# A change to a kernel

A Trainium2 kernel in Tile. Each change is traced through the code before it is run; then its result is given, and at the end why.

## The inputs

From the reference program:

~~~python
D_MODEL = 2048
BATCH = 1
SEQ = 256
DEPTH = 2
HEAD_DIM = 128
ROPE_THETA = 10000.0
LN_EPS = 1e-5
Q_BLOCK = 128
NSA_HEADS = D_MODEL // (2 * HEAD_DIM)
NSA_KV_HEADS = 2
CMP_BLOCK = 32
CMP_STRIDE = 16
SEL_BLOCK = 64
N_SELECT = 16
NSA_WINDOW = 512
NSA_Q_BLOCK = 64
SWA_HEADS = D_MODEL // (2 * HEAD_DIM)
SWA_KV_HEADS = 2
SWA_WINDOW = 128
DIL_HEADS = D_MODEL // HEAD_DIM
DIL_PATTERNS = ((128, 1), (512, 4), (2048, 16))
D_FF = 4 * D_MODEL
DN_ALPHA = (2 * DEPTH) ** 0.25
DN_BETA = (8 * DEPTH) ** -0.25
N_EVEN = (DEPTH + 1) // 2
N_ODD = DEPTH // 2
NSA_Q = NSA_HEADS * HEAD_DIM
NSA_KV = NSA_KV_HEADS * HEAD_DIM
SWA_Q = SWA_HEADS * HEAD_DIM
SWA_KV = SWA_KV_HEADS * HEAD_DIM
EVEN_WIDTHS = (NSA_Q, 3 * NSA_KV, 3 * NSA_KV, 3 * NSA_HEADS, SWA_Q, SWA_KV, SWA_KV)
EVEN_IN = sum(EVEN_WIDTHS)
EVEN_OUT = NSA_Q + SWA_Q
DIL_QKV = 3 * DIL_HEADS * HEAD_DIM
ODD_IN = len(DIL_PATTERNS) * DIL_QKV
ODD_OUT = DIL_HEADS * HEAD_DIM
~~~

The reference program's inputs, by name, type and shape:

~~~text
x: float32 [1, 256, 2048]
positions: int32 [1, 256]
e_w_in: float32 [1, 2048, 4120]
e_w_o: float32 [1, 2048, 2048]
nsa_pe_k: float32 [1, 32, 128]
nsa_pe_v: float32 [1, 32, 128]
nsa_ck_w1: float32 [1, 4096, 128]
nsa_ck_w2: float32 [1, 128, 128]
nsa_cv_w1: float32 [1, 4096, 128]
nsa_cv_w2: float32 [1, 128, 128]
swa_sinks: float32 [1, 8]
o_w_in: float32 [1, 2048, 18432]
o_w_o: float32 [1, 2048, 2048]
ln1_g: float32 [2, 2048]
ln1_b: float32 [2, 2048]
mlp_w1: float32 [2, 2048, 8192]
mlp_w2: float32 [2, 8192, 2048]
ln2_g: float32 [2, 2048]
ln2_b: float32 [2, 2048]
~~~

## The kernel

This version passes the check below.

~~~python
import math
from collections import deque
from contextlib import ExitStack
from fractions import Fraction
import numpy as np
import concourse.bass as bass
import concourse.tile as tile
from concourse import mybir
from concourse._compat import with_exitstack
F32 = mybir.dt.float32
F32R = mybir.dt.float32r
I32 = mybir.dt.int32
AF = mybir.ActivationFunctionType
OP = mybir.AluOpType
AX = mybir.AxisListType
D, T, DH, FF = 2048, 256, 128, 8192
ALPHA = 4.0 ** 0.25
SCALE = DH ** -0.5
EPS = 1e-5
NEG = -1e38
BIG = 3e38
MAGIC = 12582912.0
CM_A = 0
CM_B = 384
CM_C = 640
CM_V = 672
CM_0 = 674
CM_1 = CM_0 + 512
CM_2 = CM_1 + 128
CM_I = CM_2 + 128
CM_F = CM_I + 128
CM_S = CM_F + 1
CM_N = CM_S + 1
RAW_BUFS = 6
W_BUFS = 3
def shape_constants():
    c = np.zeros((128, CM_N), np.float32)
    q = np.arange(128)[:, None]
    neg = np.float32(NEG)
    def mask(ok):
        return np.where(ok, np.float32(0), neg)
    k1, k2 = np.arange(128)[None, :], np.arange(256)[None, :]
    c[:, CM_A:CM_A + 128] = mask(k1 <= q)
    c[:, CM_A + 128:CM_A + 384] = mask(k2 <= q + 128)
    c[:, CM_B:CM_B + 256] = mask((k2 <= q + 128) & (q + 128 - k2 < 128))
    n = np.arange(16)[None, :]
    for t in range(2):
        c[:, CM_C + 16 * t:CM_C + 16 * t + 16] = mask((16 * n + 31 <= q + 128 * t) & (n < 15))
        c[:, CM_V + t] = (q[:, 0] + 128 * t >= 31)
    pos = np.arange(256)
    tt = 4 * (pos % 64) + pos // 64
    for t in range(2):
        tq = tt[128 * t:128 * t + 128][:, None]
        c[:, CM_0 + 256 * t:CM_0 + 256 * t + 256] = mask((tt[None, :] <= tq) & (tq - tt[None, :] < 129))
    tq, tk = tt[:128][:, None], tt[None, :128]
    c[:, CM_1:CM_1 + 128] = mask((tq % 4 == tk % 4) & (tk <= tq))
    c[:, CM_2:CM_2 + 128] = mask((tq % 16 == tk % 16) & (tk <= tq))
    c[:, CM_I:CM_I + 128] = np.eye(128)
    inv = (10000.0 ** (-np.arange(0, 128, 2) / 128)).astype(np.float32)
    c[:, CM_F] = np.concatenate([inv, inv])
    c[:, CM_S] = np.where(np.arange(128) < 64, 2 * np.pi, -2 * np.pi)
    return c
def turn_pieces(n):
    pi = Fraction(31415926535897932384626433832795028841971693993751058209749445923078164, 10 ** 70)
    rest, out = 1 / (2 * pi), []
    for _ in range(n):
        m, e = math.frexp(float(rest))
        p = math.ldexp(round(math.ldexp(m, 12)), e - 12)
        out.append(p)
        rest -= Fraction(p)
    return out
@with_exitstack
def tile_hybrid_trunk(ctx: ExitStack, tc: tile.TileContext, x, positions, e_w_in, e_w_o, nsa_pe_k, nsa_pe_v,
                      nsa_ck_w1, nsa_ck_w2, nsa_cv_w1, nsa_cv_w2, swa_sinks, o_w_in, o_w_o,
                      ln1_g, ln1_b, mlp_w1, mlp_w2, ln2_g, ln2_b, consts, out):
    nc = tc.nc
    pe, act, dve, pool = nc.tensor, nc.scalar, nc.vector, nc.gpsimd
    cp = ctx.enter_context(tc.tile_pool(name="cp", bufs=1))
    big = ctx.enter_context(tc.tile_pool(name="big", bufs=1))
    wp = ctx.enter_context(tc.tile_pool(name="wp", bufs=W_BUFS))
    ap = ctx.enter_context(tc.tile_pool(name="ap", bufs=2))
    ps = ctx.enter_context(tc.tile_pool(name="ps", bufs=6, space=bass.MemoryType.PSUM))
    pm = ctx.enter_context(tc.tile_pool(name="pm", bufs=2, space=bass.MemoryType.PSUM))
    cst = cp.tile([128, CM_N], F32, name="cst")
    nc.scalar.dma_start(cst, consts)
    ident = cst[:, CM_I:CM_I + 128]
    later = deque()
    def tick(n):
        while n > 0 and later:
            try:
                next(later[0])
                n -= 1
            except StopIteration:
                later.popleft()
    def drain():
        while later:
            tick(1)
    def bank(name):
        return pm.tile([128, 512], F32, name=name, tag="m")
    def hi_lo(hi, lo, src):
        act.copy(hi, src)
        dve.tensor_tensor(lo, src, hi.bitcast(F32), op=OP.subtract)
    def pair():
        return big.tile([128, 16, 2, T], F32R, name="xc")
    def hpair():
        return big.tile([128, 16, 2, T], F32R, name="hc")
    def transposed(xc, src, c, t, n=4):
        tp = bank("tp").rearrange("p (j q) -> p j q", j=4)
        for j in range(n):
            pe.transpose(tp[:, j], src[:, (c + j) * 128:(c + j + 1) * 128], ident)
        ts = slice(t * 128, t * 128 + 128)
        hi_lo(xc[:, c:c + n, 0, ts], xc[:, c:c + n, 1, ts], tp[:, :n])
    def w_chunks(w, row0, segs, order=range(16), before=None, ticks=1):
        n = sum(b for _, b in segs)
        ck = 4 if n <= 256 else 2
        order = list(order)
        for i in range(0, 16, ck):
            if before is not None:
                before(order[i:i + ck])
            r0 = row0 + order[i] * 128
            raw = wp.tile([128, ck, n], F32, name="raw", bufs=RAW_BUFS)
            o = 0
            for c0, b in segs:
                nc.sync.dma_start(raw[:, :, o:o + b], w[r0:r0 + ck * 128, c0:c0 + b]
                                  .rearrange("(a p) n -> p a n", p=128))
                o += b
            wh = wp.tile([128, ck, n], F32R, name="wh")
            wl = wp.tile([128, ck, n], F32R, name="wl")
            hi_lo(wh, wl, raw)
            for k in range(ck):
                yield order[i + k], i + k == 0, i + k == 15, wh[:, k], wl[:, k]
            tick(ticks)
    def gemm_tok(xc, w, row0, segs, **kw):
        n = sum(b for _, b in segs)
        acc = [ps.tile([128, 512], F32, name="acc")[:, :n] for _ in range(2)]
        for kt, first, last, wh, wl in w_chunks(w, row0, segs, **kw):
            for t in range(2):
                a, b = xc[:, kt, 0, t * 128:(t + 1) * 128], xc[:, kt, 1, t * 128:(t + 1) * 128]
                pe.matmul(acc[t], lhsT=a, rhs=wh, start=first, stop=False)
                pe.matmul(acc[t], lhsT=a, rhs=wl, start=False, stop=False)
                pe.matmul(acc[t], lhsT=b, rhs=wh, start=False, stop=last)
        return acc
    def gemm_feat(xc, w, row0, col0, n, **kw):
        acc = [ps.tile([128, 512], F32, name="acc") for _ in range(n // 128)]
        for kt, first, last, wh, wl in w_chunks(w, row0, [(col0, n)], **kw):
            for f in range(n // 128):
                fs = slice(f * 128, (f + 1) * 128)
                if not last:
                    pe.matmul(acc[f], lhsT=wh[:, fs], rhs=xc[:, kt], start=first, stop=False)
                pe.matmul(acc[f][:, 0:T], lhsT=wl[:, fs], rhs=xc[:, kt, 0], start=False, stop=False)
                if last:
                    pe.matmul(acc[f], lhsT=wh[:, fs], rhs=xc[:, kt], start=False, stop=True)
        return acc
    def join(dst, acc):
        act.copy(dst, acc[:, T:2 * T])
        dve.tensor_tensor(dst, acc[:, 0:T], dst, op=OP.add)
    xnat = big.tile([128, 2, D], F32, name="xnat", tag="hc")
    for c in range(4):
        for t in range(2):
            nc.sync.dma_start(xnat[:, t, c * 512:(c + 1) * 512], x[0, t * 128:(t + 1) * 128, c * 512:(c + 1) * 512])
    xr = big.tile([128, 2, D], F32, name="xr")
    xp = x[0].rearrange("(v b) c -> b v c", b=4)
    sk = cp.tile([128, 8], F32, name="sk")
    nsk = cp.tile([128, 8], F32, name="nsk")
    half = cp.tile([128, 1], F32, name="half")
    neghalf = cp.tile([128, 1], F32, name="neghalf")
    cosT = cp.tile([128, 2, T], F32, name="cosT")
    sinT = cp.tile([128, 2, T], F32, name="sinT")
    def side_loads():
        pool.dma_start(sk, swa_sinks.to_broadcast([128, 8]))
        for b in range(4):
            pool.dma_start(xr[(b % 2) * 64:(b % 2) * 64 + 64, b // 2, :], xp[b])
        dve.memset(half, math.pi / 2)
        dve.memset(neghalf, -0.5)
        dve.tensor_scalar(nsk, sk, -1.0, None, op0=OP.mult)
        yield
    def tables():
        posi = big.tile([128, T], I32, name="posi", tag="sgb")
        pool.dma_start(posi, positions.to_broadcast([128, T]))
        t2 = lambda nm, dt=F32: ap.tile([128, T], dt, name=nm, tag="t2", bufs=T_BUFS)
        ang, al, ah, tot = t2("ang"), t2("al"), t2("ah", F32R), t2("tot")
        dve.tensor_copy(ang, posi)
        dve.tensor_scalar(ang, ang, cst[:, CM_F:CM_F + 1], None, op0=OP.mult)
        dve.tensor_copy(ah, ang)
        dve.tensor_tensor(al, ang, ah.bitcast(F32), op=OP.subtract)
        yield
        c = turn_pieces(5)
        terms = [(ah.bitcast(F32), v) for v in c] + [(al, v) for v in c[:4]]
        terms.sort(key=lambda z: abs(z[1]))
        for i, (a, v) in enumerate(terms):
            it = big.tile([128, T], I32, name="it", tag="sgb")
            dve.tensor_scalar(it, a, v, None, op0=OP.mult)
            fr = ang if i else tot
            dve.scalar_tensor_tensor(fr, a, v, it, op0=OP.mult, op1=OP.subtract)
            if i:
                dve.tensor_tensor(tot, tot, fr, op=OP.add)
            yield
        f, fa = al, ah.bitcast(F32)
        dve.tensor_scalar(ang, tot, MAGIC, MAGIC, op0=OP.add, op1=OP.subtract)
        dve.tensor_tensor(f, tot, ang, op=OP.subtract)
        dve.tensor_scalar(f, f, 0.4999999, -0.4999999, op0=OP.min, op1=OP.max)
        fa = t2("fa")
        dve.scalar_tensor_tensor(fa, f, -1.0, f, op0=OP.mult, op1=OP.max)
        act.activation(sinT[:, 0], f, AF.Sin, scale=cst[:, CM_S:CM_S + 1])
        act.activation(cosT[:, 0], fa, AF.Sin, bias=half, scale=-2 * math.pi)
        yield
        for z in (sinT, cosT):
            dve.tensor_copy(z[:, 1].rearrange("p (b v) -> p b v", b=4), z[:, 0].rearrange("p (v b) -> p b v", b=4))
        yield
    def rope(dst, perm):
        h = dst.shape[1]
        A = ap.tile([128, h, T], F32, name="ropeA", tag="t2", bufs=T_BUFS)
        B = ap.tile([128, h, T], F32, name="ropeB", tag="t2", bufs=T_BUFS)
        dve.tensor_tensor(A, dst, cosT[:, perm][:, None].to_broadcast([128, h, T]), op=OP.mult)
        for o, i in ((0, 64), (64, 0)):
            dve.tensor_tensor(B[o:o + 64], dst[i:i + 64], sinT[i:i + 64, perm][:, None].to_broadcast([64, h, T]),
                              op=OP.mult)
            if i:
                yield
        dve.tensor_tensor(dst, A, B, op=OP.add)
        yield
    def qk(n=4):
        return ap.tile([128, n, T], F32, name="qk", bufs=4)
    def vv(n=512):
        return ap.tile([128, 2, n], F32, name="vv", bufs=3)
    def feat(xc, w, col0, n, roped, perm, **kw):
        dst = qk(n // 128)
        acc = gemm_feat(xc, w, 0, col0, n, **kw)
        for f in range(n // 128):
            join(dst[:, f], acc[f])
        for f in roped:
            later.append(rope(dst[:, f:f + 2], perm))
        return dst
    def softmax_exp(s, negm, l):
        act.activation(s, s, AF.Exp, bias=negm, scale=-1.0, accum_out=l)
    def masked(dst, src, mask, init, negm):
        dve.tensor_tensor_reduce(dst, src, mask, -SCALE, init, OP.add, OP.min, negm)
    def put_o(oc, h, po, perm):
        d = (oc[:, h, 0], oc[:, h, 1])
        if perm:
            d = [z.rearrange("p (b v) -> p b v", b=4) for z in d]
            po = po.rearrange("p (v b) -> p b v", b=4)
        hi_lo(d[0], d[1], po)
    def slab():
        return big.tile([128, 8, 512], F32, name="slab", tag="sgb")
    def probs_T():
        return ap.tile([128, 4, 128], F32, name="pT", bufs=3)
    e_in = e_w_in[0]
    xc = pair()
    def first(kts):
        for t in range(2):
            transposed(xc, xnat[:, t], kts[0], t, len(kts))
    later.append(side_loads())
    later.append(tables())
    acc = gemm_tok(xc, e_in, 0, [(2048, 256), (3864, 256)], before=first)
    vS, bv = vv(256), vv(256)
    for t in range(2):
        act.copy(vS[:, t], acc[t][:, 0:256])
        act.copy(bv[:, t], acc[t][:, 256:512])
    vW = vv(256)
    gate = cp.tile([128, 2, 24], F32, name="gate")
    acc = gemm_tok(xc, e_in, 0, [(2304, 280)])
    for t in range(2):
        act.copy(vW[:, t], acc[t][:, 0:256])
        dve.tensor_scalar(gate[:, t], acc[t][:, 256:280], -80.0, None, op0=OP.max)
    def gates():
        act.activation(gate, gate, AF.Exp, scale=-1.0)
        dve.tensor_scalar(gate, gate, 1.0, None, op0=OP.add)
        dve.reciprocal(gate, gate)
        yield
    gq = gate.rearrange("p q (h b) -> p b h q", b=3)
    drain()
    kcT = cp.tile([128, 2, 16], F32, name="kcT")
    pool.memset(kcT, 0.0)
    vc = cp.tile([16, 2, 128], F32, name="vc")
    pool.memset(vc, 0.0)
    def compress(src, pe_in, w1, w2, finish):
        pen = ap.tile([32, 128], F32, name="pen", bufs=1)
        pool.dma_start(pen, pe_in)
        w2s = ap.tile([128, 128], F32, name="w2s", bufs=1)
        pool.dma_start(w2s, w2)
        tp = bank("tp")
        pe.transpose(tp[:, 0:32], pen, cst[0:32, CM_I:CM_I + 32])
        peT = ap.tile([128, 32], F32, name="peT", bufs=1)
        act.copy(peT, tp[:, 0:32])
        ph = bank("ph")
        yield
        blk = big.tile([128, 2, 16, 2, 15], F32, name="blk", tag="sgb")
        for a in range(2):
            for g in range(2):
                dve.tensor_tensor(blk[:, a, :, g], src[:, g, 16 * a:16 * a + 240].rearrange("p (n s) -> p s n", s=16),
                                  peT[:, 16 * a:16 * a + 16][:, :, None].to_broadcast([128, 16, 15]), op=OP.add)
            for j in range(16):
                if j % 8 == 0:
                    wr = wp.tile([128, 8, 128], F32, name="wr", tag="raw", bufs=RAW_BUFS)
                    r0 = (a * 16 + j) * 128
                    nc.sync.dma_start(wr, w1[r0:r0 + 1024].rearrange("(j d) o -> d j o", d=128))
                pe.matmul(ph[:, 0:30], lhsT=wr[:, j % 8], rhs=blk[:, a, j], start=a == 0 and j == 0,
                          stop=a == 1 and j == 15)
                if j % 8 == 7:
                    yield
        u = ap.tile([128, 30], F32, name="u")
        v = ap.tile([128, 30], F32, name="v")
        h = ap.tile([128, 30], F32, name="h")
        act.copy(h, ph[:, 0:30])
        dve.tensor_tensor(u, h, h, op=OP.mult)
        dve.tensor_tensor(u, u, h, op=OP.mult)
        dve.scalar_tensor_tensor(u, u, 0.044715, h, op0=OP.mult, op1=OP.add)
        act.activation(v, u, AF.Tanh, scale=math.sqrt(2.0 / math.pi))
        dve.tensor_scalar(v, v, 1.0, 0.5, op0=OP.add, op1=OP.mult)
        dve.tensor_tensor(h, v, h, op=OP.mult)
        yield
        finish(h, w2s)
        yield
    def finish_k(h, w2s):
        pk = bank("pk")
        pe.matmul(pk[:, 0:30], lhsT=w2s, rhs=h, start=True, stop=True)
        act.copy(kcT[:, :, 0:15], pk[:, 0:30].rearrange("p (g n) -> p g n", g=2))
    def finish_v(h, w2s):
        pv = bank("pv")
        for g in range(2):
            pe.matmul(pv[0:15, g * 128:(g + 1) * 128], lhsT=h[:, g * 15:(g + 1) * 15], rhs=w2s, start=True, stop=True)
        act.copy(vc[0:15], pv[0:15, 0:256].rearrange("p (g n) -> p g n", g=2))
    def swa(qT, g):
        nm = ap.tile([128, 8], F32, name="nm")
        l = ap.tile([128, 8], F32, name="l")
        S = slab()
        for h in range(4):
            sc = bank("sc")
            pe.matmul(sc[:, 0:128], lhsT=qT[:, h, 0:128], rhs=bkT[:, g, 0:128], start=True, stop=True)
            pe.matmul(sc[:, 128:384], lhsT=qT[:, h, 128:256], rhs=bkT[:, g, 0:256], start=True, stop=True)
            s = S[:, h]
            hs = nsk[:, 4 * g + h:4 * g + h + 1]
            for t, cs, cm in ((0, slice(0, 128), CM_A), (1, slice(128, 384), CM_B)):
                i = 2 * h + t
                masked(s[:, cs], sc[:, cs], cst[:, cm:cm + 128 * (t + 1)], hs, nm[:, i:i + 1])
                softmax_exp(s[:, cs], nm[:, i:i + 1], l[:, i:i + 1])
            yield
        e = ap.tile([128, 8], F32, name="e")
        dve.tensor_tensor(e.rearrange("p (h q) -> p h q", q=2), nm.rearrange("p (h q) -> p h q", q=2),
                          sk[:, 4 * g:4 * g + 4][:, :, None].to_broadcast([128, 4, 2]), op=OP.add)
        act.activation(e, e, AF.Exp)
        dve.tensor_tensor(l, l, e, op=OP.add)
        r = ap.tile([128, 8], F32, name="r")
        dve.reciprocal(r, l)
        for h in range(4):
            s = S[:, h]
            dve.tensor_scalar(s[:, 0:128], s[:, 0:128], r[:, 2 * h:2 * h + 1], None, op0=OP.mult)
            dve.tensor_scalar(s[:, 128:384], s[:, 128:384], r[:, 2 * h + 1:2 * h + 2], None, op0=OP.mult)
            tp = bank("tp").rearrange("p (j q) -> p j q", j=4)
            for j in range(3):
                pe.transpose(tp[:, j], s[:, j * 128:(j + 1) * 128], ident)
            pT = probs_T()
            act.copy(pT[:, 0:3], tp[:, 0:3])
            yield
            po = bank("po")
            pe.matmul(po[:, 0:256], lhsT=bv[:, 0, g * 128:(g + 1) * 128], rhs=pT[:, 0:2], start=True, stop=False)
            pe.matmul(po[:, 128:256], lhsT=bv[:, 1, g * 128:(g + 1) * 128], rhs=pT[:, 2], start=False, stop=True)
            put_o(oc, 8 + 4 * g + h, po[:, 0:256], True)
            yield
    def nsa(qT, g):
        gs = slice(4 * g, 4 * g + 4)
        scc = bank("scc")
        for h in range(4):
            for t in range(2):
                i = 2 * h + t
                pe.matmul(scc[:, i * 16:(i + 1) * 16], lhsT=qT[:, h, t * 128:(t + 1) * 128], rhs=kcT[:, g],
                          start=True, stop=True)
        c = ap.tile([128, 8, 16], F32, name="c")
        dve.tensor_tensor(c.rearrange("p (h q) n -> p h q n", q=2),
                          scc[:, 0:128].rearrange("p (h q n) -> p h q n", q=2, n=16),
                          cst[:, CM_C:CM_C + 32].rearrange("p (q n) -> p q n", q=2)[:, None].to_broadcast([128, 4, 2, 16]),
                          op=OP.add)
        cm = ap.tile([128, 8], F32, name="cm")
        dve.tensor_reduce(cm, c, axis=AX.X, op=OP.max)
        dve.tensor_tensor(c, c, cm[:, :, None].to_broadcast([128, 8, 16]), op=OP.subtract)
        act.activation(c, c, AF.Exp, scale=SCALE)
        yield
        cl = ap.tile([128, 8], F32, name="cl")
        dve.tensor_reduce(cl, c, axis=AX.X, op=OP.add)
        dve.reciprocal(cl, cl)
        cl2 = cl.rearrange("p (h q) -> p h q", q=2)
        dve.tensor_tensor(cl2, cl2, gq[:, 0, gs], op=OP.mult)
        dve.tensor_tensor(cl2, cl2, cst[:, CM_V:CM_V + 2][:, None].to_broadcast([128, 4, 2]), op=OP.mult)
        dve.tensor_tensor(c, c, cl[:, :, None].to_broadcast([128, 8, 16]), op=OP.mult)
        yield
        S = slab()
        L = ap.tile([128, 4, 2, 2], F32, name="nl")
        nm = ap.tile([128, 4, 2, 2], F32, name="nnm")
        for h in range(4):
            for t in range(2):
                n = 128 * (t + 1)
                sc = bank("sc")
                s = S[:, 2 * h + t]
                q = qT[:, h, t * 128:(t + 1) * 128]
                for b, k in ((0, kA[:, 2 + g]), (1, kW[:, g])):
                    pe.matmul(sc[:, b * n:(b + 1) * n], lhsT=q, rhs=k[:, :n], start=True, stop=True)
                m = cst[:, CM_A + 128 * t:CM_A + 128 * t + n]
                for b in range(2):
                    bs = slice(b * n, (b + 1) * n)
                    masked(s[:, bs], sc[:, bs], m, BIG, nm[:, h, b, t:t + 1])
                    softmax_exp(s[:, bs], nm[:, h, b, t:t + 1], L[:, h, b, t:t + 1])
                yield
        dve.reciprocal(L, L)
        for h in range(4):
            l = L[:, h]
            dve.tensor_tensor(l, l, gq[:, 1:3, 4 * g + h], op=OP.mult)
            pTa, pTb = probs_T(), probs_T()
            tpa = bank("tpa").rearrange("p (j q) -> p j q", j=4)
            tpb = bank("tpb").rearrange("p (j q) -> p j q", j=4)
            for t in range(2):
                n = 128 * (t + 1)
                s = S[:, 2 * h + t]
                for b in range(2):
                    dve.tensor_scalar(s[:, b * n:(b + 1) * n], s[:, b * n:(b + 1) * n], l[:, b, t:t + 1], None,
                                      op0=OP.mult)
                    pe.transpose(tpa[:, 2 * b + t], s[:, b * n:b * n + 128], ident)
                    if t:
                        pe.transpose(tpb[:, b], s[:, b * n + 128:b * n + 256], ident)
                pe.transpose(tpb[0:16, 2 + t], c[:, 2 * h + t], ident)
            act.copy(pTa, tpa)
            act.copy(pTb[:, 0:2], tpb[:, 0:2])
            act.copy(pTb[0:16, 2:4], tpb[0:16, 2:4])
            yield
            po = bank("po")
            gw = slice(g * 128, (g + 1) * 128)
            pe.matmul(po[:, 0:256], lhsT=vS[:, 0, gw], rhs=pTa[:, 0:2], start=True, stop=False)
            pe.matmul(po[:, 0:256], lhsT=vW[:, 0, gw], rhs=pTa[:, 2:4], start=False, stop=False)
            pe.matmul(po[:, 0:256], lhsT=vc[:, g], rhs=pTb[0:16, 2:4], start=False, stop=False)
            pe.matmul(po[:, 128:256], lhsT=vS[:, 1, gw], rhs=pTb[:, 0], start=False, stop=False)
            pe.matmul(po[:, 128:256], lhsT=vW[:, 1, gw], rhs=pTb[:, 1], start=False, stop=True)
            put_o(oc, 4 * g + h, po[:, 0:256], True)
            yield
    kv = feat(xc, e_in, 1536, 512, (0,), 0)
    kW, vcT = kv[:, 0:2], kv[:, 2:4]
    later.append(compress(vcT, nsa_pe_v[0], nsa_cv_w1[0], nsa_cv_w2[0], finish_v))
    kA = feat(xc, e_in, 1024, 512, (0, 2), 0)
    later.append(compress(kA, nsa_pe_k[0], nsa_ck_w1[0], nsa_ck_w2[0], finish_k))
    later.append(gates())
    bkT = feat(xc, e_in, 3608, 256, (0,), 0, ticks=2)
    oc = hpair()
    for g in range(2):
        later.append(swa(feat(xc, e_in, 2584 + 512 * g, 512, (0, 2), 0, ticks=2), g))
    for g in range(2):
        later.append(nsa(feat(xc, e_in, 512 * g, 512, (0, 2), 0, ticks=3), g))
    st = [cp.tile([128, 4, 6], F32, name=f"st{t}") for t in range(2)]
    def add_to(acc, nb, fac, stats):
        for t in range(2):
            z = xr[:, t, nb * 512:(nb + 1) * 512]
            dve.scalar_tensor_tensor(z, z, fac, acc[t], op0=OP.mult, op1=OP.add)
            if stats:
                dve.bn_stats(st[t][:, nb], z)
    def load_gb(g_in, b_in, i):
        gb = big.tile([128, 2, D], F32, name="gb", tag="sgb")
        pool.dma_start(gb[:, 0], g_in[i:i + 1].to_broadcast([128, D]))
        pool.dma_start(gb[:, 1], b_in[i:i + 1].to_broadcast([128, D]))
        return gb
    def layer_norm(gb, each):
        mv = [ap.tile([128, 2], F32, name=f"mv{t}") for t in range(2)]
        rs = [ap.tile([128, 1], F32, name=f"rs{t}") for t in range(2)]
        for t in range(2):
            dve.bn_aggr(mv[t], st[t])
            dve.tensor_scalar(mv[t][:, 1:2], mv[t][:, 1:2], EPS, None, op0=OP.add)
            pool.tensor_tensor(rs[t], mv[t][:, 1:2], neghalf, op=OP.pow)
        for c in range(4):
            cs = slice(c * 512, (c + 1) * 512)
            for t in range(2):
                z = xr[:, t, cs]
                dve.scalar_tensor_tensor(z, z, mv[t][:, 0:1], gb[:, 0, cs], op0=OP.subtract, op1=OP.mult)
                dve.scalar_tensor_tensor(z, z, rs[t], gb[:, 1, cs], op0=OP.mult, op1=OP.add)
                each(c, t)
    def project(w, order, done, gin, bin_, i):
        def before(kts):
            if kts[0] in done:
                drain()
        gb = None
        for nb in range(4):
            acc = gemm_tok(oc, w, 0, [(nb * 512, 512)], order=order, before=before, ticks=4)
            if gb is None:
                gb = load_gb(gin, bin_, i)
            add_to(acc, nb, ALPHA, True)
        xc = pair()
        layer_norm(gb, lambda c, t: transposed(xc, xr[:, t], 4 * c, t))
        return xc
    def mlp(xc, w1, w2):
        for f in range(4):
            hc = hpair()
            def square(z, k):
                dve.scalar_tensor_tensor(z, z, 0.0, z, op0=OP.max, op1=OP.mult)
                hi_lo(hc[:, k:k + 2, 0], hc[:, k:k + 2, 1], z)
                yield
            for nb in range(4):
                acc = gemm_feat(xc, w1, 0, f * 2048 + nb * 512, 512)
                for i in range(2):
                    z = ap.tile([128, 2, T], F32, name="z", tag="t2", bufs=T_BUFS)
                    for j in range(2):
                        join(z[:, j], acc[2 * i + j])
                    later.append(square(z, 4 * nb + 2 * i))
            for nb in range(4):
                acc = gemm_tok(hc, w2, f * 2048, [(nb * 512, 512)],
                               before=lambda kts: drain() if kts[0] >= 12 else None)
                add_to(acc, nb, ALPHA if f == 0 else 1.0, f == 3)
    xc = project(e_w_o[0], list(range(8, 16)) + list(range(8)), (4,), ln1_g, ln1_b, 0)
    gb = load_gb(ln2_g, ln2_b, 0)
    mlp(xc, mlp_w1[0], mlp_w2[0])
    xc = pair()
    layer_norm(gb, lambda c, t: transposed(xc, xr[:, t], 4 * c, t))
    o_in = o_w_in[0]
    oc = hpair()
    def dilated_scores(qT, kT, g, s, nm):
        for h in range(4):
            sc = bank("sc")
            n = 256 if g == 0 else 128
            o = (0, 256, 384)[g]
            for t in range(2):
                i = 2 * h + t
                ks = slice(0, 256) if g == 0 else slice(t * 128, t * 128 + 128)
                pe.matmul(sc[:, t * n:(t + 1) * n], lhsT=qT[:, h, t * 128:(t + 1) * 128], rhs=kT[:, h, ks],
                          start=True, stop=True)
                mo = (CM_0 + 256 * t, CM_1, CM_2)[g]
                masked(s[:, i, o:o + n], sc[:, t * n:(t + 1) * n], cst[:, mo:mo + n],
                       BIG if g == 0 else nm[:, g - 1, i:i + 1], nm[:, g, i:i + 1])
            yield
    def dilated_exp(s, nm, r):
        l = ap.tile([128, 8], F32, name="l")
        for i in range(8):
            softmax_exp(s[:, i], nm[:, 2, i:i + 1], l[:, i:i + 1])
            if i % 2:
                yield
        dve.reciprocal(r, l)
    def dilated_out(s, r, V, hb):
        for h in range(4):
            pTa = ap.tile([128, 2, 2, 128], F32, name="pT", bufs=3)
            pTb = ap.tile([128, 2, 2, 128], F32, name="pT", bufs=3)
            for t in range(2):
                i = 2 * h + t
                dve.tensor_scalar(s[:, i], s[:, i], r[:, i:i + 1], None, op0=OP.mult)
                tp = bank("tp").rearrange("p (j q) -> p j q", j=4)
                for j in range(4):
                    pe.transpose(tp[:, j], s[:, i, j * 128:(j + 1) * 128], ident)
                act.copy(pTa[:, :, t], tp[:, 0:2])
                act.copy(pTb[:, :, t], tp[:, 2:4])
            yield
            po = bank("po")
            hc = slice(h * 128, (h + 1) * 128)
            pe.matmul(po[:, 0:256], lhsT=V[0][:, 0, hc], rhs=pTa[:, 0], start=True, stop=False)
            pe.matmul(po[:, 0:256], lhsT=V[0][:, 1, hc], rhs=pTa[:, 1], start=False, stop=False)
            for t in range(2):
                for g in (1, 2):
                    pe.matmul(po[:, t * 128:(t + 1) * 128], lhsT=V[g][:, t, hc], rhs=pTb[:, g - 1, t],
                              start=False, stop=t == 1 and g == 2)
            put_o(oc, 4 * hb + h, po[:, 0:256], False)
            yield
    for hb in range(4):
        s = None
        for g in range(3):
            col = g * 6144 + hb * 512
            qT = feat(xc, o_in, col, 512, (0, 2), 1, ticks=2)
            kT = feat(xc, o_in, col + 2048, 512, (0, 2), 1, ticks=2)
            if s is None:
                drain()
                s = slab()
                nm = ap.tile([128, 3, 8], F32, name="nm3")
                r = ap.tile([128, 8], F32, name="r")
            later.append(dilated_scores(qT, kT, g, s, nm))
        later.append(dilated_exp(s, nm, r))
        V = []
        for g in range(3):
            acc = gemm_tok(xc, o_in, 0, [(g * 6144 + 4096 + hb * 512, 512)], ticks=2)
            v = vv()
            V.append(v)
            for t in range(2):
                act.copy(v[:, t], acc[t])
        later.append(dilated_out(s, r, V, hb))
    xc = project(o_w_o[0], list(range(16)), (12,), ln1_g, ln1_b, 1)
    gb = load_gb(ln2_g, ln2_b, 1)
    mlp(xc, mlp_w1[1], mlp_w2[1])
    ov = out[0].rearrange("(v b) c -> b v c", b=4)
    def store(c, t):
        cs = slice(c * 512, (c + 1) * 512)
        for u in range(2):
            nc.sync.dma_start(ov[2 * t + u][:, cs], xr[u * 64:(u + 1) * 64, t, cs])
    layer_norm(gb, store)
T_BUFS = 6
_INS = ['x', 'positions', 'e_w_in', 'e_w_o', 'nsa_pe_k', 'nsa_pe_v', 'nsa_ck_w1', 'nsa_ck_w2', 'nsa_cv_w1',
        'nsa_cv_w2', 'swa_sinks', 'o_w_in', 'o_w_o', 'ln1_g', 'ln1_b', 'mlp_w1', 'mlp_w2', 'ln2_g', 'ln2_b']
def kernel(**inputs):
    import concourse.bacc as _bacc
    from concourse.bass_utils import run_bass_kernel_spmd as _run
    nc = _bacc.Bacc("TRN2", target_bir_lowering=False, num_devices=1)
    arrays, args = {}, []
    given = [(n, np.ascontiguousarray(inputs[n])) for n in _INS] + [("consts", shape_constants())]
    for name, a in given:
        arrays[f"in_{name}_dram"] = a
        args.append(nc.dram_tensor(f"in_{name}_dram", a.shape, mybir.dt.from_np(a.dtype), kind="ExternalInput").ap())
    args.append(nc.dram_tensor("out_0_dram", (1, T, D), F32, kind="ExternalOutput").ap())
    with tile.TileContext(nc) as tc:
        tile_hybrid_trunk(tc, *args)
    r = _run(nc, [arrays], core_ids=[0])
    return r.results[0]["out_0_dram"]
~~~

## The check

Each version is built for the chip and then run in the instruction-level simulator with its race detector on. The run must end, and the outputs must be finite and agree with the reference within bounds. A version can fail by a data race, a semaphore race, a deadlock, NaN or inf, wrong values, a read of memory that it has not written, or a refusal by the build. The simulator fills memory that was never written with NaN and refuses most reads of bytes that still belong to an earlier tile. Tile gives a tile its slot at its first write; tiles of one tag take their slots in the order in which the code first writes them, while other ready work may be reordered; a deadlock over slots is found when the kernel is built.

## Change 1, to the kernel above

~~~diff
--- before.py
+++ after.py
@@ -20,17 +20,18 @@
 NEG = -1e38
 BIG = 3e38
 MAGIC = 12582912.0
-CM_A = 0
-CM_B = 384
-CM_C = 640
-CM_V = 672
-CM_0 = 674
+CM_I = 0
+CM_F = 128
+CM_S = 129
+CM_H = 130
+CM_A = 130
+CM_B = CM_A + 384
+CM_C = CM_B + 256
+CM_V = CM_C + 32
+CM_0 = CM_V + 2
 CM_1 = CM_0 + 512
 CM_2 = CM_1 + 128
-CM_I = CM_2 + 128
-CM_F = CM_I + 128
-CM_S = CM_F + 1
-CM_N = CM_S + 1
+CM_N = CM_2 + 128
 RAW_BUFS = 6
 W_BUFS = 3
 def shape_constants():
@@ -82,7 +83,7 @@
     ps = ctx.enter_context(tc.tile_pool(name="ps", bufs=6, space=bass.MemoryType.PSUM))
     pm = ctx.enter_context(tc.tile_pool(name="pm", bufs=2, space=bass.MemoryType.PSUM))
     cst = cp.tile([128, CM_N], F32, name="cst")
-    nc.scalar.dma_start(cst, consts)
+    nc.scalar.dma_start(cst[:, :CM_H], consts[:, :CM_H])
     ident = cst[:, CM_I:CM_I + 128]
     later = deque()
     def tick(n):
@@ -92,8 +93,8 @@
                 n -= 1
             except StopIteration:
                 later.popleft()
-    def drain():
-        while later:
+    def finish(gen):
+        while gen in later:
             tick(1)
     def bank(name):
         return pm.tile([128, 512], F32, name=name, tag="m")
@@ -110,7 +111,7 @@
             pe.transpose(tp[:, j], src[:, (c + j) * 128:(c + j + 1) * 128], ident)
         ts = slice(t * 128, t * 128 + 128)
         hi_lo(xc[:, c:c + n, 0, ts], xc[:, c:c + n, 1, ts], tp[:, :n])
-    def w_chunks(w, row0, segs, order=range(16), before=None, ticks=1):
+    def w_chunks(w, row0, segs, order=range(16), before=None, ticks=None):
         n = sum(b for _, b in segs)
         ck = 4 if n <= 256 else 2
         order = list(order)
@@ -129,7 +130,7 @@
             hi_lo(wh, wl, raw)
             for k in range(ck):
                 yield order[i + k], i + k == 0, i + k == 15, wh[:, k], wl[:, k]
-            tick(ticks)
+            tick(ticks or (1 if len(later) < LAG else 2))
     def gemm_tok(xc, w, row0, segs, **kw):
         n = sum(b for _, b in segs)
         acc = [ps.tile([128, 512], F32, name="acc")[:, :n] for _ in range(2)]
@@ -155,7 +156,7 @@
         act.copy(dst, acc[:, T:2 * T])
         dve.tensor_tensor(dst, acc[:, 0:T], dst, op=OP.add)
     xnat = big.tile([128, 2, D], F32, name="xnat", tag="hc")
-    for c in range(4):
+    def load_x(c):
         for t in range(2):
             nc.sync.dma_start(xnat[:, t, c * 512:(c + 1) * 512], x[0, t * 128:(t + 1) * 128, c * 512:(c + 1) * 512])
     xr = big.tile([128, 2, D], F32, name="xr")
@@ -167,16 +168,18 @@
     cosT = cp.tile([128, 2, T], F32, name="cosT")
     sinT = cp.tile([128, 2, T], F32, name="sinT")
     def side_loads():
-        pool.dma_start(sk, swa_sinks.to_broadcast([128, 8]))
+        nc.sync.dma_start(cst[:, CM_H:], consts[:, CM_H:])
+        nc.sync.dma_start(sk, swa_sinks.to_broadcast([128, 8]))
+        dve.tensor_scalar(nsk, sk, -1.0, None, op0=OP.mult)
+        yield
         for b in range(4):
-            pool.dma_start(xr[(b % 2) * 64:(b % 2) * 64 + 64, b // 2, :], xp[b])
+            nc.sync.dma_start(xr[(b % 2) * 64:(b % 2) * 64 + 64, b // 2, :], xp[b])
+            yield
+    def tables():
+        posi = big.tile([128, T], I32, name="posi", tag="sgb")
         dve.memset(half, math.pi / 2)
         dve.memset(neghalf, -0.5)
-        dve.tensor_scalar(nsk, sk, -1.0, None, op0=OP.mult)
-        yield
-    def tables():
-        posi = big.tile([128, T], I32, name="posi", tag="sgb")
-        pool.dma_start(posi, positions.to_broadcast([128, T]))
+        nc.scalar.dma_start(posi, positions.to_broadcast([128, T]))
         t2 = lambda nm, dt=F32: ap.tile([128, T], dt, name=nm, tag="t2", bufs=T_BUFS)
         ang, al, ah, tot = t2("ang"), t2("al"), t2("ah", F32R), t2("tot")
         dve.tensor_copy(ang, posi)
@@ -244,14 +247,17 @@
     def slab():
         return big.tile([128, 8, 512], F32, name="slab", tag="sgb")
     def probs_T():
-        return ap.tile([128, 4, 128], F32, name="pT", bufs=3)
+        return ap.tile([128, 4, 128], F32, name="pT", bufs=P_BUFS)
     e_in = e_w_in[0]
     xc = pair()
+    load_x(0)
     def first(kts):
         for t in range(2):
             transposed(xc, xnat[:, t], kts[0], t, len(kts))
+        if kts[0] % 4 == 2 and kts[0] < 14:
+            load_x(kts[0] // 4 + 1)
+    later.append(tables())
     later.append(side_loads())
-    later.append(tables())
     acc = gemm_tok(xc, e_in, 0, [(2048, 256), (3864, 256)], before=first)
     vS, bv = vv(256), vv(256)
     for t in range(2):
@@ -269,7 +275,6 @@
         dve.reciprocal(gate, gate)
         yield
     gq = gate.rearrange("p q (h b) -> p b h q", b=3)
-    drain()
     kcT = cp.tile([128, 2, 16], F32, name="kcT")
     pool.memset(kcT, 0.0)
     vc = cp.tile([16, 2, 128], F32, name="vc")
@@ -343,20 +348,27 @@
         dve.tensor_tensor(l, l, e, op=OP.add)
         r = ap.tile([128, 8], F32, name="r")
         dve.reciprocal(r, l)
-        for h in range(4):
+        P = {}
+        def probs(h):
             s = S[:, h]
             dve.tensor_scalar(s[:, 0:128], s[:, 0:128], r[:, 2 * h:2 * h + 1], None, op0=OP.mult)
             dve.tensor_scalar(s[:, 128:384], s[:, 128:384], r[:, 2 * h + 1:2 * h + 2], None, op0=OP.mult)
             tp = bank("tp").rearrange("p (j q) -> p j q", j=4)
             for j in range(3):
                 pe.transpose(tp[:, j], s[:, j * 128:(j + 1) * 128], ident)
-            pT = probs_T()
+            pT = P[h] = probs_T()
             act.copy(pT[:, 0:3], tp[:, 0:3])
-            yield
+        def values(h):
+            pT = P.pop(h)
             po = bank("po")
             pe.matmul(po[:, 0:256], lhsT=bv[:, 0, g * 128:(g + 1) * 128], rhs=pT[:, 0:2], start=True, stop=False)
             pe.matmul(po[:, 128:256], lhsT=bv[:, 1, g * 128:(g + 1) * 128], rhs=pT[:, 2], start=False, stop=True)
             put_o(oc, 8 + 4 * g + h, po[:, 0:256], True)
+        for h in range(5):
+            if h < 4:
+                probs(h)
+            if h:
+                values(h - 1)
             yield
     def nsa(qT, g):
         gs = slice(4 * g, 4 * g + 4)
@@ -402,10 +414,11 @@
                     softmax_exp(s[:, bs], nm[:, h, b, t:t + 1], L[:, h, b, t:t + 1])
                 yield
         dve.reciprocal(L, L)
-        for h in range(4):
+        P = {}
+        def probs(h):
             l = L[:, h]
             dve.tensor_tensor(l, l, gq[:, 1:3, 4 * g + h], op=OP.mult)
-            pTa, pTb = probs_T(), probs_T()
+            pTa, pTb = P[h] = probs_T(), probs_T()
             tpa = bank("tpa").rearrange("p (j q) -> p j q", j=4)
             tpb = bank("tpb").rearrange("p (j q) -> p j q", j=4)
             for t in range(2):
@@ -421,7 +434,8 @@
             act.copy(pTa, tpa)
             act.copy(pTb[:, 0:2], tpb[:, 0:2])
             act.copy(pTb[0:16, 2:4], tpb[0:16, 2:4])
-            yield
+        def values(h):
+            pTa, pTb = P.pop(h)
             po = bank("po")
             gw = slice(g * 128, (g + 1) * 128)
             pe.matmul(po[:, 0:256], lhsT=vS[:, 0, gw], rhs=pTa[:, 0:2], start=True, stop=False)
@@ -430,6 +444,11 @@
             pe.matmul(po[:, 128:256], lhsT=vS[:, 1, gw], rhs=pTb[:, 0], start=False, stop=False)
             pe.matmul(po[:, 128:256], lhsT=vW[:, 1, gw], rhs=pTb[:, 1], start=False, stop=True)
             put_o(oc, 4 * g + h, po[:, 0:256], True)
+        for h in range(5):
+            if h < 4:
+                probs(h)
+            if h:
+                values(h - 1)
             yield
     kv = feat(xc, e_in, 1536, 512, (0,), 0)
     kW, vcT = kv[:, 0:2], kv[:, 2:4]
@@ -437,12 +456,15 @@
     kA = feat(xc, e_in, 1024, 512, (0, 2), 0)
     later.append(compress(kA, nsa_pe_k[0], nsa_ck_w1[0], nsa_ck_w2[0], finish_k))
     later.append(gates())
-    bkT = feat(xc, e_in, 3608, 256, (0,), 0, ticks=2)
+    bkT = feat(xc, e_in, 3608, 256, (0,), 0)
     oc = hpair()
+    need = {}
     for g in range(2):
-        later.append(swa(feat(xc, e_in, 2584 + 512 * g, 512, (0, 2), 0, ticks=2), g))
+        later.append(swa(feat(xc, e_in, 2584 + 512 * g, 512, (0, 2), 0), g))
+        need[8 + 4 * g] = later[-1]
     for g in range(2):
-        later.append(nsa(feat(xc, e_in, 512 * g, 512, (0, 2), 0, ticks=3), g))
+        later.append(nsa(feat(xc, e_in, 512 * g, 512, (0, 2), 0), g))
+        need[4 * g] = later[-1]
     st = [cp.tile([128, 4, 6], F32, name=f"st{t}") for t in range(2)]
     def add_to(acc, nb, fac, stats):
         for t in range(2):
@@ -452,8 +474,8 @@
                 dve.bn_stats(st[t][:, nb], z)
     def load_gb(g_in, b_in, i):
         gb = big.tile([128, 2, D], F32, name="gb", tag="sgb")
-        pool.dma_start(gb[:, 0], g_in[i:i + 1].to_broadcast([128, D]))
-        pool.dma_start(gb[:, 1], b_in[i:i + 1].to_broadcast([128, D]))
+        nc.sync.dma_start(gb[:, 0], g_in[i:i + 1].to_broadcast([128, D]))
+        nc.sync.dma_start(gb[:, 1], b_in[i:i + 1].to_broadcast([128, D]))
         return gb
     def layer_norm(gb, each):
         mv = [ap.tile([128, 2], F32, name=f"mv{t}") for t in range(2)]
@@ -469,13 +491,13 @@
                 dve.scalar_tensor_tensor(z, z, mv[t][:, 0:1], gb[:, 0, cs], op0=OP.subtract, op1=OP.mult)
                 dve.scalar_tensor_tensor(z, z, rs[t], gb[:, 1, cs], op0=OP.mult, op1=OP.add)
                 each(c, t)
-    def project(w, order, done, gin, bin_, i):
+    def project(w, order, need, gin, bin_, i):
         def before(kts):
-            if kts[0] in done:
-                drain()
+            if kts[0] in need:
+                finish(need[kts[0]])
         gb = None
         for nb in range(4):
-            acc = gemm_tok(oc, w, 0, [(nb * 512, 512)], order=order, before=before, ticks=4)
+            acc = gemm_tok(oc, w, 0, [(nb * 512, 512)], order=order, before=before, ticks=3)
             if gb is None:
                 gb = load_gb(gin, bin_, i)
             add_to(acc, nb, ALPHA, True)
@@ -485,6 +507,7 @@
     def mlp(xc, w1, w2):
         for f in range(4):
             hc = hpair()
+            need = {}
             def square(z, k):
                 dve.scalar_tensor_tensor(z, z, 0.0, z, op0=OP.max, op1=OP.mult)
                 hi_lo(hc[:, k:k + 2, 0], hc[:, k:k + 2, 1], z)
@@ -496,17 +519,19 @@
                     for j in range(2):
                         join(z[:, j], acc[2 * i + j])
                     later.append(square(z, 4 * nb + 2 * i))
+                    need[4 * nb + 2 * i] = later[-1]
             for nb in range(4):
                 acc = gemm_tok(hc, w2, f * 2048, [(nb * 512, 512)],
-                               before=lambda kts: drain() if kts[0] >= 12 else None)
+                               before=lambda kts: finish(need[kts[0]]))
                 add_to(acc, nb, ALPHA if f == 0 else 1.0, f == 3)
-    xc = project(e_w_o[0], list(range(8, 16)) + list(range(8)), (4,), ln1_g, ln1_b, 0)
+    xc = project(e_w_o[0], list(range(8, 16)) + list(range(8)), need, ln1_g, ln1_b, 0)
     gb = load_gb(ln2_g, ln2_b, 0)
     mlp(xc, mlp_w1[0], mlp_w2[0])
     xc = pair()
     layer_norm(gb, lambda c, t: transposed(xc, xr[:, t], 4 * c, t))
     o_in = o_w_in[0]
     oc = hpair()
+    need = {}
     def dilated_scores(qT, kT, g, s, nm):
         for h in range(4):
             sc = bank("sc")
@@ -529,9 +554,11 @@
                 yield
         dve.reciprocal(r, l)
     def dilated_out(s, r, V, hb):
-        for h in range(4):
-            pTa = ap.tile([128, 2, 2, 128], F32, name="pT", bufs=3)
-            pTb = ap.tile([128, 2, 2, 128], F32, name="pT", bufs=3)
+        P = {}
+        def probs(h):
+            pTa = ap.tile([128, 2, 2, 128], F32, name="pT", bufs=P_BUFS)
+            pTb = ap.tile([128, 2, 2, 128], F32, name="pT", bufs=P_BUFS)
+            P[h] = pTa, pTb
             for t in range(2):
                 i = 2 * h + t
                 dve.tensor_scalar(s[:, i], s[:, i], r[:, i:i + 1], None, op0=OP.mult)
@@ -540,7 +567,8 @@
                     pe.transpose(tp[:, j], s[:, i, j * 128:(j + 1) * 128], ident)
                 act.copy(pTa[:, :, t], tp[:, 0:2])
                 act.copy(pTb[:, :, t], tp[:, 2:4])
-            yield
+        def values(h):
+            pTa, pTb = P.pop(h)
             po = bank("po")
             hc = slice(h * 128, (h + 1) * 128)
             pe.matmul(po[:, 0:256], lhsT=V[0][:, 0, hc], rhs=pTa[:, 0], start=True, stop=False)
@@ -550,15 +578,21 @@
                     pe.matmul(po[:, t * 128:(t + 1) * 128], lhsT=V[g][:, t, hc], rhs=pTb[:, g - 1, t],
                               start=False, stop=t == 1 and g == 2)
             put_o(oc, 4 * hb + h, po[:, 0:256], False)
+        for h in range(5):
+            if h < 4:
+                probs(h)
+            if h:
+                values(h - 1)
             yield
     for hb in range(4):
         s = None
         for g in range(3):
             col = g * 6144 + hb * 512
-            qT = feat(xc, o_in, col, 512, (0, 2), 1, ticks=2)
-            kT = feat(xc, o_in, col + 2048, 512, (0, 2), 1, ticks=2)
+            qT = feat(xc, o_in, col, 512, (0, 2), 1)
+            kT = feat(xc, o_in, col + 2048, 512, (0, 2), 1)
             if s is None:
-                drain()
+                if hb:
+                    finish(need[4 * hb - 4])
                 s = slab()
                 nm = ap.tile([128, 3, 8], F32, name="nm3")
                 r = ap.tile([128, 8], F32, name="r")
@@ -566,13 +600,14 @@
         later.append(dilated_exp(s, nm, r))
         V = []
         for g in range(3):
-            acc = gemm_tok(xc, o_in, 0, [(g * 6144 + 4096 + hb * 512, 512)], ticks=2)
+            acc = gemm_tok(xc, o_in, 0, [(g * 6144 + 4096 + hb * 512, 512)])
             v = vv()
             V.append(v)
             for t in range(2):
                 act.copy(v[:, t], acc[t])
         later.append(dilated_out(s, r, V, hb))
-    xc = project(o_w_o[0], list(range(16)), (12,), ln1_g, ln1_b, 1)
+        need[4 * hb] = later[-1]
+    xc = project(o_w_o[0], list(range(16)), need, ln1_g, ln1_b, 1)
     gb = load_gb(ln2_g, ln2_b, 1)
     mlp(xc, mlp_w1[1], mlp_w2[1])
     ov = out[0].rearrange("(v b) c -> b v c", b=4)
@@ -582,6 +617,8 @@
             nc.sync.dma_start(ov[2 * t + u][:, cs], xr[u * 64:(u + 1) * 64, t, cs])
     layer_norm(gb, store)
 T_BUFS = 6
+LAG = 4
+P_BUFS = 4
 _INS = ['x', 'positions', 'e_w_in', 'e_w_o', 'nsa_pe_k', 'nsa_pe_v', 'nsa_ck_w1', 'nsa_ck_w2', 'nsa_cv_w1',
         'nsa_cv_w2', 'swa_sinks', 'o_w_in', 'o_w_o', 'ln1_g', 'ln1_b', 'mlp_w1', 'mlp_w2', 'ln2_g', 'ln2_b']
 def kernel(**inputs):
~~~

### Trace

1. Hunks in order.
 - CM_* offsets: `cst` columns permuted, new `CM_H = 130`.
 - `cst` load split: scalar DMA loads `[:, :CM_H]`, the rest moves to `side_loads`.
 - `drain()` becomes `finish(gen)`; `w_chunks` gets an adaptive tick count (LAG 4).
 - `load_x(c)` loads `xnat` in pieces (tag hc).
 - `side_loads`/`tables`: DMAs leave pool, memsets move, queue order swaps.
 - `probs_T` and dilated pT tiles: `bufs=P_BUFS` (4, was 3).
 - The `drain()` before `kcT` goes.
 - `swa`, `nsa`, `dilated_out`: `probs(h)`, then `values(h-1)`.
 - `need` dictionaries in the even layer, `project`, `mlp` and the odd layer; `load_gb` on sync.

2. Do the new columns tile the constant array? I 0..127, F 128, S 129, A 130..513, B 514..769, C 770..801, V 802..803, 0 at 804..1315, 1 at 1316..1443, 2 at 1444..1571, `CM_N` 1572. The count equals the old one. Every name is used symbolically in `shape_constants`, so no column overlaps.

3. Who writes `cst` before each read? `ident` and `CM_F`, `CM_S` lie below 130 and come from the first DMA. Masks are read by `swa`, `nsa` and the dilated scores only. `tick` advances only `later[0]`, so `side_loads` is traced before any generator appended after it. That order closes the masks, `sk` and `nsk`.

4. Is `xnat` loaded before transposes? `load_x(0)` precedes the gemm and covers kt 0..3. Segments total 512, so ck = 2 and starts are 0, 2, ..., 14. `kts[0] % 4 == 2 and kts[0] < 14` fires at 2, 6, 10 and loads c = 1, 2, 3; kt 4, 8, 12 follow. All 16 blocks are loaded in time.

5. Are `cosT`, `sinT`, `half`, `neghalf`, `xr` written before reads without the drain? `tables` has 1 + 9 + 1 + 1 = 12 yields, `side_loads` 5. The first two gemms give 8 ticks each (two in the queue, below LAG): 16. The first chunk of the `kv` gemm gives the seventeenth. The first rope is appended after that gemm. `half` is set in the first step of `tables`, before the Sin. `neghalf` is read in `layer_norm`. `xr` is first read in `add_to`, after `finish(need[8])`. Tile tracks each of these.

6. Does `finish` clash with the parameter of `compress`? That parameter shadows only inside `compress`, where `finish_k` or `finish_v` is meant. `while gen in later` compares generators by identity and ends once tick pops the exhausted one. No generator calls `finish`.

7. Does `project` read `oc` before heads are written? Even order starts 8, 10, 12, 14, 0, 2, 4, 6; keys 8, 12 (`swa`), 0, 4 (`nsa`) cover four heads each. Odd keys 0, 4, 8, 12 match `4 * hb + h`. FIFO retires everything earlier. `load_gb` follows nb = 0, when the slab readers are all traced, so tag sgb with one buffer frees. The closure `oc` is rebound only afterwards.

8. `mlp`: `need` keys 0, 2, ..., 14 equal the chunk starts of 512-wide w2, so `need[kts[0]]` never misses. Each `square` costs one tick; eight ticks per gemm retire two squares, so `z` in t2 stays within six. `hc` is rebound after all squares ran.

9. qk has 4 slots. Could fewer ticks deadlock the even layer? After `kv`, `kA`, `bkT` and the first swa q, all four are live. The second swa gemm starts with [rope 1 left, rope, rope, swa0]. Its eight chunks issue 2, then seven single ticks: ropes finish, and swa0 steps 1 to 4 trace all score reads. That q is released for tile 5.

10. Tile 6 (nsa0 q): the gemm starts with swa0 having five steps left, two ropes, swa1. Ticks run 2, 2, 2, 1, 1, 1, 1, 1 = 11: swa0 5, ropes 4, swa1 2. Heads 2 and 3 of swa1 still read `bkT` and q when the join first writes tile 6, and `kv`, `kA` are live. Is this a cycle? Those reads need pm banks, the slab already held, masks and `nsk`; none needs tile 6 or the next gemm's `acc`. Their matmuls are ready work that can be scheduled ahead of the blocked join. Both slots then free, for tiles 6 and 7. The circle does not form.

11. Odd layer: q0, k0, q1, k1 fill qk. Ropes 8 steps plus scores 4 are 12; the q1 gemm gives 11 steps, k1's first chunk the twelfth, so q2's write comes after. For hb > 0, `finish(need[4 * hb - 4])` retires the previous out before the slab and the vv tiles are rewritten. The three vv slots and sgb are free then.

12. pT pipelining: in `nsa`, `probs(h)` writes two while two of h-1 await `values(h-1)`: 4 = P_BUFS. Dilated is the same; `swa` needs two. pm banks: tpa and tpb free after their copies, then po is written; po depends on no later bank. `ph` in `compress` holds one of two, with no eager bank use beside it.

13. Space with pT grown by 2048, in bytes per partition, padded to 32.
 - cp: 6304 + 128 + 4096 + 192 + 128 + 1024 + 192 = 12064.
 - big: hc 32768, xr 16384, xc 32768, sgb 16384 = 98304.
 - wp: 24576 + 12288 + 12288 = 49152.
 - ap: t2 12288, qk 16384, vv 12288, pT 8192, pen/w2s/peT 1152, u/v/h 768, the small ones (nm, l, e, r, cm, cl 384; c 1024; nl, nnm 256; nm3 192; mv, rs 256) 2112 = 53184.
 - Total 212704. The Trainium skill's SBUF page gives about 208 KiB usable, 212992. It fits on these figures, by a narrow margin.

14. New operands: sync and scalar DMAs carry equal dtypes (int32 positions to int32 `posi`, fp32 elsewhere), so no cast is asked of the hardware-generated path, which the DMA page of the Trainium skill restricts to GpSimd. Broadcast sources repeat only the source. `xr` halves are disjoint partitions.

15. Forecast: no ordering fault was found. The riskiest new access is the first write of the nsa0 `qk` tile while swa1 still reads; it closes because the remaining score reads need only pm banks and a slab already held. The residual risk is the narrow margin, where a small hidden reservation would turn into a build refusal.

Verdict before the run: it passes the check (chance of passing: 80 in 100).

### Result

The version passed the check.

## Why change 1 passed

A near version read memory that it had not written, or went out of bounds:

~~~text
RuntimeError: Attempt to read data for sbuf tensor hc_1108 (id: 165) accessed memory that's potentially conflicting with
  - xnat_75 (line 158, id: 7)
~~~

From that version to this one (the hunks that bear on the fault; 6 others are left out):

~~~diff
--- before.py
+++ after.py
@@ -94,6 +94,6 @@
             except StopIteration:
                 later.popleft()
-    def drain():
-        while later:
+    def finish(gen):
+        while gen in later:
             tick(1)
     def bank(name):
@@ -131,5 +131,5 @@
             for k in range(ck):
                 yield order[i + k], i + k == 0, i + k == 15, wh[:, k], wl[:, k]
-            tick(ticks)
+            tick(ticks or (1 if len(later) < LAG else 2))
     def gemm_tok(xc, w, row0, segs, **kw):
         n = sum(b for _, b in segs)
@@ -459,8 +459,11 @@
     bkT = feat(xc, e_in, 3608, 256, (0,), 0)
     oc = hpair()
+    need = {}
     for g in range(2):
         later.append(swa(feat(xc, e_in, 2584 + 512 * g, 512, (0, 2), 0), g))
+        need[8 + 4 * g] = later[-1]
     for g in range(2):
         later.append(nsa(feat(xc, e_in, 512 * g, 512, (0, 2), 0), g))
+        need[4 * g] = later[-1]
     st = [cp.tile([128, 4, 6], F32, name=f"st{t}") for t in range(2)]
     def add_to(acc, nb, fac, stats):
@@ -489,11 +492,11 @@
                 dve.scalar_tensor_tensor(z, z, rs[t], gb[:, 1, cs], op0=OP.mult, op1=OP.add)
                 each(c, t)
-    def project(w, order, done, gin, bin_, i):
+    def project(w, order, need, gin, bin_, i):
         def before(kts):
-            if kts[0] in done:
-                drain()
+            if kts[0] in need:
+                finish(need[kts[0]])
         gb = None
         for nb in range(4):
-            acc = gemm_tok(oc, w, 0, [(nb * 512, 512)], order=order, before=before, ticks=4)
+            acc = gemm_tok(oc, w, 0, [(nb * 512, 512)], order=order, before=before, ticks=3)
             if gb is None:
                 gb = load_gb(gin, bin_, i)
@@ -516,9 +520,10 @@
                         join(z[:, j], acc[2 * i + j])
                     later.append(square(z, 4 * nb + 2 * i))
+                    need[4 * nb + 2 * i] = later[-1]
             for nb in range(4):
                 acc = gemm_tok(hc, w2, f * 2048, [(nb * 512, 512)],
-                               before=lambda kts: drain() if kts[0] >= 12 else None)
+                               before=lambda kts: finish(need[kts[0]]))
                 add_to(acc, nb, ALPHA if f == 0 else 1.0, f == 3)
-    xc = project(e_w_o[0], list(range(8, 16)) + list(range(8)), (4,), ln1_g, ln1_b, 0)
+    xc = project(e_w_o[0], list(range(8, 16)) + list(range(8)), need, ln1_g, ln1_b, 0)
     gb = load_gb(ln2_g, ln2_b, 0)
     mlp(xc, mlp_w1[0], mlp_w2[0])
~~~

The place most likely to break is the read of `oc` in `project`. `oc` takes the bytes that `xnat` held under `tag="hc"`, and its heads are written by queued generators. The change removes most explicit tick counts, so more of the queue is pending when `project` begins.

`need[4 * g] = later[-1]`, with `finish(need[kts[0]])` run before each keyed chunk, traces all four heads of a group before the first `oc` read of that group. Tile orders only accesses that are traced, so a read traced ahead of its writer is not held for it. This follows from dependencies being tracked through the accesses traced so far, and the message bears it out.

In `project` the near version drained only at `(4,)`. A recount at one tick per chunk, not run, gives 43 steps pending when `project` begins. The chunks 8, 10, 12 and 14 at `ticks=4` take 16, leaving 27: nsa1 with its ropes 19, nsa0 8. So the chunk starting at 0 reads heads 0 and 1 unwritten. The message names `hc_1108` against `xnat_75`, which fits this first `hc` tile; the exact head is likely.

The kernel before the change had larger tick counts and an early `drain()`. By the same count 6 steps were left at chunk 0, all in nsa1: 22 pending when `project` begins, less 16.

On a chip. No chip run of this version is shown, and a pass in the simulator leaves that open.

The trace in hindsight. Step 7 decided it: it matched the chunk starts 8, 12, 0, 4 to the generator keys, and the odd keys too. Step 15 instead ranked the `qk` slot wait first.

One count is false, though its conclusion holds. Step 11's "Ropes 8 steps plus scores 4 are 12" holds for no hb. For hb > 0 the 5 steps of the previous `dilated_out` run in the q0 gemm, and at every hb the q0 ropes run in the k0 gemm. So 4 rope steps and 4 score steps remain, and the q1 gemm's 8 ticks cover them. That is the safer side.

Recounts of steps 5, 9, 10 and 13 agree, down to 212704 bytes. The result settles the space doubt and the slot wait of step 10, which relied on ready work being reordered.

To carry over. When a full drain of queued generators is replaced by per-group waits, or tick counts fall, check that every group a chunk reads is finished before that chunk's read is traced, starting with the first group in the read order.
